# A change to a kernel

A Trainium2 kernel in raw Bass. Each change is traced through the code before it is run; then its result is given, and at the end why.

## The inputs

From the reference program:

~~~python
D_MODEL = 1024
BATCH = 1
SEQ = 256
DEPTH = 2
N_MIXERS = 2
N_RWKV_LAYERS = (DEPTH + 1) // 2
N_GMLP_LAYERS = DEPTH // 2
N_MEM = 256
RWKV_HEAD = 64
RWKV_HEADS = D_MODEL // RWKV_HEAD
LORA_DECAY = 64
LORA_AAA = 64
LORA_GATE = 160
GN_EPS = 64e-5
GMLP_CHUNK = 128
GMLP_WIDTH = 2 * D_MODEL
GMLP_GROUP_DIM = 128
GMLP_GROUPS = GMLP_WIDTH // GMLP_GROUP_DIM
XATTN_HEADS = 4
XATTN_HEAD_DIM = D_MODEL // XATTN_HEADS
D_FF = 2816
RMS_EPS = 1e-6
N_A_LAYERS = DEPTH // 2
N_B_LAYERS = DEPTH - N_A_LAYERS
A_HEADS = 8
A_KEY_DIM = 128
A_VAL_DIM = D_MODEL // A_HEADS
A_FORGET_DIM = A_HEADS * A_KEY_DIM
A_VAL_WIDTH = A_HEADS * A_VAL_DIM
A_IN_WIDTH = 2 * A_FORGET_DIM + 2 * A_VAL_WIDTH
A_CHUNK = 64
B_WINDOWS = (128, 512, 2048)
B_DILATIONS = (1, 4, 16)
B_GROUPS = 3
B_HEADS = 16
B_HEAD_DIM = D_MODEL // B_HEADS
B_QKV_WIDTH = B_GROUPS * B_HEADS * B_HEAD_DIM
B_BLOCK = 128
NUM_BUCKETS = 32
MAX_DISTANCE = 2048
EPS = 1e-6
_drawn_inputs = setup_inputs
def setup_inputs(seed=0):
    out = dict(first_inputs(seed))
    for name, value in second_inputs(seed + 1).items():
        if name != "x":
            out[name + "_2"] = value
    return out
def setup_inputs(seed=0):
    import zlib
    import numpy as np
    out = dict(_drawn_inputs(seed))
    spreads = {}
    factors = {'mem_norm': 4.624,
     'xattn_norm': 7.285,
     'rwkv_w1': 3.633,
     'rwkv_w2': 3.595,
     'rwkv_k_k': 2.846,
     'rwkv_ln_b': 6.795,
     'gmlp_v_norm': 5.664,
     'k_gain_2': 4.108,
     'b_q_gain_2': 3.857}
    for name, (base, spread) in spreads.items():
        noise = np.random.default_rng([zlib.crc32(name.encode()), seed]).standard_normal(out[name].shape)
        drawn = base * np.exp(spread * noise) if base else spread * noise
        out[name] = __import__('jax').numpy.asarray(drawn.astype(out[name].dtype))
    for name, factor in factors.items():
        out[name] = (out[name] * factor).astype(out[name].dtype)
    return out
~~~

## The kernel

This version passes the check below. Parts that the changes do not touch are left out, as marked.

~~~python
from contextlib import ExitStack
import math
import numpy as np
import concourse.bass as bass
from concourse import mybir
F32 = mybir.dt.float32
F32R = mybir.dt.float32r
I32 = mybir.dt.int32
ALU = mybir.AluOpType
ACT = mybir.ActivationFunctionType
AX = mybir.AxisListType
P = 128
T = 256
D = 1024
NC = D // P
F = 2816
FC = F // P
RING = 4
ENTRY_BANKS = (6, 7)
WIDE = FC // 2
EPS = 1e-6
KB = 1024
# ... lines 23 to 25 left out
    def done(self, ins, label):
        ins.then_inc(self.sem, 1)
        self.n += 1
        self.counts[label] = self.n
    def wait(self, eng, label):
        eng.wait_ge(self.sem, self.counts.get(label, 1))
# ... lines 32 to 38 left out
    at, out = 0, {}
# ... lines 40 to 54 left out
HEAD = 64
GROUPS = 3
# ... lines 57 to 72 left out
def column_masks():
    low = (np.arange(P) < CHUNK).astype(np.float32)
    cols = [low, 1 - low, -low, low - 1, np.full(P, EPS), np.full(P, 64e-5), np.ones(P),
# ... lines 76 to 122 left out
    base, row = 0, {8: 0, WIDE: 0}
    for s in out:
        s.base, s.row = base, row[s.width]
# ... lines 126 to 162 left out
        self.hi = sb("hi", [P, RING, WIDE * P], F32R)
        self.lo = sb("lo", [P, RING, WIDE * P], F32R)
# ... lines 165 to 170 left out
        self.cols = sb("cols", [P, ONE_HOT + 15])
        self.masks = sb("masks", [P, len(MASKS), P])
        self.sel = sb("sel", [P, NC * 16])
        self.base = -(-nc.sbuf_base // 64) * 64
# ... lines 175 to 183 left out
        self.RKV = self.at("RKV", 84 * KB, [P, T])
# ... lines 185 to 195 left out
        self.bank = [ctx.enter_context(nc.psum_tensor(f"bank{b}", [P, 512], F32)) for b in range(8)]
        self.ident, self.ones, self.head_ones = self.mask("identity"), self.mask("ones"), self.mask("head_ones")
        self.landed = [sem(f"slab_landed{q}") for q in range(RING)]
        self.hi_ready = sem("hi_ready")
        self.lo_ready = sem("lo_ready")
        self.slab_used = sem("slab_used")
        self.banks_freed = sem("banks_freed")
# ... lines 203 to 223 left out
        self.pe_done = Steps(sem("mixer_products"), counts.setdefault("mixer_products", {}))
        self.act_done = Steps(sem("mixer_activations"), counts.setdefault("mixer_activations", {}))
        self.dve_done = Steps(sem("mixer_vectors"), counts.setdefault("mixer_vectors", {}))
        self.pool_done = Steps(sem("mixer_pool"), counts.setdefault("mixer_pool", {}))
        self.loads_before = 0
    def at(self, name, offset, shape, dt=F32):
        size = 4 * int(np.prod(shape[1:]))
        assert offset + size <= self.limit, (name, offset, size, self.limit)
        return self.nc.alloc_sbuf_tensor_at(name, shape, dt, offset=self.base + offset)
# ... lines 233 to 239 left out
class Shared:
# ... lines 241 to 292 left out
        for cols in (slice(0, T - 64), slice(T - 64, T)):
            pe.matmul(out[:, cols], wh, xl[:, cols], start=False, stop=False)
    def pe_slab(self, pe, s, bank, moving, ready=None, chunks=range(NC), first=True, whole=True, spare=3, parted=False):
        k, q = self.k, s % RING
        pe.wait_ge(k.lo_ready, s + 1)
        pe.wait_ge(k.banks_freed, RING + s + 1 - spare)
        out = bank[:, :T]
        for kc in chunks:
            if ready:
                ready(kc)
            xh, xl = moving(kc)
            wh, wl = (w[:, q, kc * P:(kc + 1) * P] for w in (k.hi, k.lo))
            last = kc == NC - 1
            pe.matmul(out, wh, xh, start=first and kc == 0, stop=False)
            if parted and kc == 3:
                self.pe_parted(pe, out, wh, xl)
            else:
                pe.matmul(out, wh, xl, start=False, stop=False)
            mm = pe.matmul(out, wl, xh, start=False, stop=last)
        if whole:
            mm.then_inc(k.slab_used, 1)
    def pe_keep_awake(self, pe, n, weights, moving=None):
# ... lines 315 to 335 left out
    def pe_stage(self, pe, st, moving, ready, between=None, after_first=None, rest=False, chunks_first=False, pair=False, entry=False):
        k = self.k
        def first_pair(middle):
            for chunks in (range(st.width - 1), range(st.width - 1, st.width)):
                if chunks.start and middle:
                    middle()
                for q in range(2):
# ... lines 343 to 346 left out
                    for kc in chunks:
                        ready(0, kc)
                        xh, xl = moving(0, kc)
                        wh, wl = (w[:, q, kc * P:(kc + 1) * P] for w in (k.hi, k.lo))
# ... lines 351 to 355 left out
        def body(i, skip=0, parted=False):
            for q in range(skip, RING):
# ... lines 358 to 362 left out
                for kc in range(st.width):
# ... lines 364 to 366 left out
                    wh, wl = (w[:, q, kc * P:(kc + 1) * P] for w in (k.hi, k.lo))
# ... lines 368 to 375 left out
        def by_chunks():
            for kc in range(st.width):
                ready(0, kc)
                for q in range(RING):
# ... lines 380 to 383 left out
                    wh, wl = (w[:, q, kc * P:(kc + 1) * P] for w in (k.hi, k.lo))
# ... lines 385 to 457 left out
    def prep(self, eng, e, src, gain, c, split=True, square=True, wait=None):
        k, twice = self.k, gain == "final_norm"
        ns, nq = self.split_n[e] + c, self.square_n[e] + c
        scale = k.both_gains[:, c:c + 1] if twice else k.v1(gain, c)
# ... lines 462 to 571 left out
    def norm_twice(self, eng, e, then=None):
# ... lines 573 to 579 left out
        elif e == "act":
            eng.wait_ge(k.ss_ready, n + 1)
            eng.wait_ge(k.rstd_ready, n)
            eng.activation(k.STD[:], k.bank[4][:, :T], ACT.Sqrt, bias=k.both_gains[:, NC:NC + 1], scale=1.0 / D).then_inc(k.std_ready, 1)
            eng.activation(k.FSTD[:], k.bank[4][:, T:], ACT.Sqrt, bias=k.col(C_EPS), scale=1.0 / D).then_inc(k.fstd_ready, 1)
# ... lines 585 to 598 left out
    def norm_exp(self, eng, e):
        k, n = self.k, self.norm_n[e]
        if e == "act":
            eng.wait_ge(k.ss_ready, n + 1)
            eng.activation(k.STD[:], k.bank[4][:, :T], ACT.Ln, bias=k.col(C_EPS), scale=1.0 / D).then_inc(k.std_ready, 1)
            eng.wait_ge(k.std_ready, n + 1)
            eng.activation(k.R[:], k.STD[:], ACT.Exp, scale=-0.5).then_inc(k.rstd_ready, 1)
        self.norm_n[e] += 1
class FeedForward:
    def __init__(self, sh, name, order, nxt, keys_next=False, keys_now=False, normed_twice=False):
        self.sh, self.k, self.n, self.next_gain = sh, sh.k, order, nxt
# ... lines 610 to 614 left out
        sh, k = self.sh, self.k
# ... lines 616 to 621 left out
        done = 2 + FC * self.n
# ... lines 623 to 625 left out
    def act(self, act):
        sh, k, st = self.sh, self.k, self.st_in
# ... lines 628 to 630 left out
        def body(i, ahead, split_before=False):
            for j in range(2):
# ... lines 633 to 642 left out
                act.activation(k.Ah[:, bass.ds(m, 1), :].rearrange("p a t -> p (a t)"), k.act32[:, j, :],
                               ACT.Copy).then_inc(k.ah_ready, 1)
# ... lines 645 to 650 left out
    def dve(self, dve):
        sh, k, st = self.sh, self.k, self.st_in
# ... lines 653 to 661 left out
        def body(i, ahead, split_before=False, entry_banks=False):
            for j in range(2):
# ... lines 664 to 666 left out
                dve.wait_ge(k.slab_used, s + 1)
# ... lines 668 to 671 left out
                dve.wait_ge(k.slab_used, s + 2)
                dve.wait_ge(k.a_ready, g + 1)
                dve.tensor_tensor(k.up[:, j, :], up_bank[:, :T], k.R[:], ALU.mult).then_inc(k.banks_freed, 2)
                dve.wait_ge(k.silu_done, g + 3)
                dve.wait_ge(k.banks_freed, RING + s + 2)
# ... lines 677 to 682 left out
                dve.tensor_tensor(k.Al[:, bass.ds(m, 1), :].rearrange("p a t -> p (a t)"), k.act32[:, j, :],
                                  k.Ah[:, bass.ds(m, 1), :].rearrange("p a t -> p (a t)").bitcast(F32),
                                  ALU.subtract).then_inc(k.al_ready, 1)
# ... lines 686 to 694 left out
class Memory:
    def __init__(self, sh):
        self.sh, self.k, self.st = sh, sh.k, sh.stage["mem_kv"]
        k = sh.k
        self.M = k.at("mem_x", 88 * KB, [P, NC, T])
        self.VT = k.at("mem_vt", k.A0 + 8 * KB, [P, NC, T])
    def pe_half(self, pe, i):
        sh, k, n = self.sh, self.k, self.sh.split_n["pe"]
        s, half = i // 2, i % 2
        sh.pe_slab(pe, self.st.base + s, k.bank[s], lambda kc: (k.Hh[:, kc, :], k.Hl[:, kc, :]),
                   (lambda kc: pe.wait_ge(k.h_lo, n + kc + 1)) if s == 0 else None, chunks=range(4 * half, 4 * half + 4),
                   first=half == 0, whole=half == 1, spare=RING)
    def pe_rest(self, pe):
        sh = self.sh
        sh.split_n["pe"] += NC
        sh.pe_stage_h(pe, self.st, rest=True)
    def pe_values(self, pe):
        k = self.k
        for b in range(4):
            pe.wait_ge(k.banks_freed, RING + self.st.base + NC + 2 * b + 2)
            for j in range(4):
                c, half = 2 * b + j // 2, j % 2
                ins = pe.transpose(k.bank[4 + b][:, j * P:(j + 1) * P], self.VT[:, c, half * P:(half + 1) * P], k.ident)
            k.pe_done.done(ins, f"mem.vt{b}")
# ... lines 719 to 731 left out
    def dve_slab(self, dve, s):
        sh, k, st = self.sh, self.k, self.st
        at, q = st.base + s, s % RING
# ... lines 735 to 737 left out
        dve.wait_ge(k.slab_used, at + 1)
        dve.tensor_tensor(out, k.bank[q][:, :T], k.R[:], ALU.mult).then_inc(k.banks_freed, 1)
        sh.dve_lo(dve, at + RING, q, st.width if s + RING < st.slabs else st.ahead)
    def act_values(self, act):
        k = self.k
        for b in range(4):
            k.pe_done.wait(act, f"mem.vt{b}")
            src = k.bank[4 + b][:].rearrange("p (c h j) -> p c h j", c=2, h=2)
            dst = k.memv[:, :, 2 * b * P:(2 * b + 2) * P].rearrange("p h (c j) -> p c h j", c=2)
            k.act_done.done(act.activation(dst, src, ACT.Copy), f"mem.v{b}")
class CrossAttention:
    HEADS, DH = 4, 256
    def __init__(self, sh, name, nxt):
        self.sh, self.k, self.name, self.next_gain = sh, sh.k, name, nxt
# ... lines 752 to 760 left out
    def pe(self, pe):
        sh, k, n = self.sh, self.k, self.name
        sh.pe_first_stage(pe, self.sq)
        def scores(h):
            pe.wait_ge(k.banks_freed, RING + self.sq.base + 2 * h + 2)
# ... lines 766 to 805 left out
        sh, k, n = self.sh, self.k, self.name
# ... lines 807 to 830 left out
        sh, k, n = self.sh, self.k, self.name
# ... lines 832 to 858 left out
class GatedMlp:
    G = 16
    def __init__(self, sh, name, nxt):
        self.sh, self.k, self.next_gain = sh, sh.k, nxt
# ... lines 863 to 867 left out
        self.VT = k.at("gVT", a + 32 * KB, [P, 2 * self.G, P])
# ... lines 869 to 878 left out
    def pe(self, pe):
        sh, k, G = self.sh, self.k, self.G
        sh.pe_first_stage(pe, self.uv, pair=True)
        def slab(s):
            sh.pe_slab(pe, self.uv.base + s, k.bank[s % RING], lambda kc: (k.Hh[:, kc, :], k.Hl[:, kc, :]), spare=RING, parted=s == 2)
# ... lines 884 to 887 left out
        def turn(b):
            k.dve_done.wait(pe, f"g.vn{2 * b + 1}")
            if b >= 2:
                k.act_done.wait(pe, f"g.vt{b - 2}")
# ... lines 892 to 895 left out
        def mix(b):
            k.act_done.wait(pe, f"g.vt{b}")
# ... lines 898 to 920 left out
    def act(self, act):
        sh, k, st, G = self.sh, self.k, self.uv, self.G
# ... lines 923 to 928 left out
        def gelu(s):
            act.wait_ge(k.banks_freed, RING + st.base + s + 1)
# ... lines 931 to 941 left out
        def turned(b):
            k.pe_done.wait(act, f"g.vt{b}")
# ... lines 944 to 966 left out
    def dve(self, dve):
        sh, k, st, G = self.sh, self.k, self.uv, self.G
        sh.norm(dve, "dve")
        dve.wait_ge(k.rstd_ready, sh.norm_n["dve"])
        def slab(s):
            dve.wait_ge(k.slab_used, st.base + s + 1)
            dve.wait_ge(k.gelu_done, s + 1)
            dve.tensor_tensor(self.TMP[:, s % RING, :], k.bank[s % RING][:, :T], k.R[:], ALU.mult).then_inc(k.banks_freed, 1)
            sh.dve_lo(dve, st.base + s + RING, s % RING, 8)
# ... lines 976 to 983 left out
        def scale(g):
# ... lines 985 to 1028 left out
class Hgrn2:
    H = 8
    def __init__(self, sh, name, nxt):
        self.sh, self.k, self.next_gain = sh, sh.k, nxt
# ... lines 1033 to 1035 left out
        self.Q, self.CUM, self.K, self.V, self.G = (big(n, a + 8 * KB * j) for j, n in enumerate(("Q", "CUM", "K", "V", "G")))
        self.VT = k.at("hVT", a + 40 * KB, [P, 2, D])
# ... lines 1038 to 1049 left out
    def subtract(self, eng, done, n):
# ... lines 1051 to 1065 left out
    def pe(self, pe):
        sh, k, H = self.sh, self.k, self.H
# ... lines 1068 to 1071 left out
        def gram(n):
# ... lines 1073 to 1086 left out
            for b in range(self.quarters(n)):
                if n == 0:
                    k.act_done.wait(pe, f"h.vt{b}")
                elif n == 1:
                    k.dve_done.wait(pe, f"h.take0.{b}")
                elif n == 2:
                    pe.wait_ge(k.banks_freed, RING + g + NC)
# ... lines 1094 to 1099 left out
        def turn_values():
            pe.wait_ge(k.banks_freed, RING + g)
# ... lines 1102 to 1138 left out
    def act(self, act):
        sh, k, H = self.sh, self.k, self.H
# ... lines 1141 to 1146 left out
        def silu(i, q):
            act.wait_ge(k.banks_freed, RING + st.base + RING * i + q + 1)
# ... lines 1149 to 1170 left out
        sh.act_stage(act, st, silu, split_first=True)
        sh.act_stage(act, sh.stage["hgrn_f"])
        act.wait_ge(k.banks_freed, RING + sh.stage["hgrn_f"].base + NC)
# ... lines 1174 to 1187 left out
        for j in range(NC):
            split("g", j)
            if j == 1:
                for b in range(4):
                    k.pe_done.wait(act, f"h.vt{b}")
# ... lines 1193 to 1198 left out
        act.wait_ge(k.banks_freed, RING + sh.stage["hgrn_g"].base + NC)
# ... lines 1200 to 1219 left out
    def dve(self, dve):
        sh, k, H, C = self.sh, self.k, self.H, self.C
        def d(ins, label):
            k.dve_done.done(ins, label)
            k.dve_done.wait(dve, label)
# ... lines 1225 to 1238 left out
        def multiply(n):
# ... lines 1240 to 1242 left out
            else:
                b = 1 << s
                a, q, kk = (x[:].rearrange("p c (n b) -> p (c n) b", b=2 * b) for x in (a, self.Q, self.K))
# ... lines 1246 to 1271 left out
        def slab(x, dst, j):
            s = sh.stage[f"hgrn_{x}"].base + j
            dve.wait_ge(k.slab_used, s + 1)
            dve.tensor_tensor(dst[:, j, :], k.bank[s % RING][:, :T], k.R[:], ALU.mult).then_inc(k.banks_freed, 1)
            sh.dve_lo(dve, s + RING, s % RING, 8)
# ... lines 1277 to 1337 left out
class Dilated:
    FIRST, ORDER = (tuple((x, g) for x in order for g in ((2, 0, 1) if x == "v" else range(GROUPS))) for order in ("kqv", "qkv"))
    def __init__(self, sh, name, nxt):
        self.sh, self.k, self.next_gain = sh, sh.k, nxt
        k, a = sh.k, sh.k.A0
        nc = k.nc
        self.base = sh.stage["dil_k0"].base
# ... lines 1345 to 1353 stand in the diff
        self.RQ = k.at("dRQ", a + 37 * KB + 64, [P, 2, 2, GROUPS, 2])
        self.GG = k.at("dGG", a + 37 * KB + 192, [P, GROUPS])
        self.RR = k.at("dRR", a + 38 * KB, [P, T])
        self.RC = k.at("dRC", a + 39 * KB, [P, 2, 2])
        self.B = [k.at(f"dB{z}", (86 + 6 * z) * KB, [P, 2, GROUPS, T]) for z in range(2)]
        self.BT = k.at("dBT", 98 * KB, [BUCKETS + GROUPS, REACH])
        self.BL = k.at("dBL", 99 * KB + 512, [BUCKETS + GROUPS, 48])
# ... lines 1361 to 1369 left out
    def slab(self, c, x, g):
        return self.base + 9 * c + self.order(c).index((x, g))
    def bank(self, s):
        c, i = divmod(s - self.base, 9)
        return self.k.bank[(8 * c + min(i, 7)) % 3]
    def spare(self, c, i):
# ... lines 1376 to 1387 left out
    def sp(self, sp):
        sh, k = self.sh, self.k
        for c in range(NC):
            for x, g in self.order(c):
                s = self.slab(c, x, g)
                sp.wait_ge(k.lo_ready, s - (RING - 1))
                sh.sp_slab(sp, s % RING, sh.stage[f"dil_{x}{g}"].row + c)
    def pe(self, pe):
        sh, k = self.sh, self.k
        n = sh.split_n["pe"]
        sh.split_n["pe"] += NC
        for c in range(NC):
            for i, (x, g) in enumerate(self.order(c)):
                s = self.slab(c, x, g)
# ... lines 1402 to 1413 stand in the diff
                if c == 0 and i == 1:
                    sh.norm(pe, "pe")
# ... lines 1416 to 1419 left out
                if i - (2 if c else 4) in range(GROUPS):
                    self.pe_query_sums(pe, c, i - (2 if c else 4))
                if c == 0 and i == 4:
                    for half in range(2):
                        ins = pe.matmul(k.bank[7][:, 12 + 2 * half:14 + 2 * half], k.RKV[:, half * P:(half + 1) * P],
                                        k.ident[:, 0:2], start=True, stop=True)
# ... lines 1426 to 1429 left out
                    self.pe_transposes(pe, c - 1, 0)
                if c and i == 6:
# ... lines 1432 to 1437 stand in the diff
        s, last = self.so.base, NC - 1
# ... lines 1439 to 1445 stand in the diff
        sh.pe_slab(pe, s, k.bank[0], moving, ready, chunks=late, first=False, whole=False)
        self.pe_transposes(pe, last, 1)
        for m in range(1, 4):
            sh.pe_slab(pe, s + m, k.bank[m], moving, chunks=late, first=False, whole=False, spare=RING)
# ... lines 1450 to 1452 left out
        for m in range(4):
            sh.pe_slab(pe, s + m, k.bank[m], moving, ready, chunks=range(last - 1, last), first=False, whole=False, spare=RING)
        for m in range(4):
            sh.pe_slab(pe, s + m, k.bank[m], moving, ready, chunks=range(last, NC), first=False, spare=RING)
        for m in range(4, NC):
# ... lines 1458 to 1490 stand in the diff
        if g == 0 and c >= 2:
            k.dve_done.wait(pe, f"d.ol{c - 2}")
        for half in range(2):
            at = 2 * (GROUPS * half + g)
# ... lines 1495 to 1515 left out
    def pe_transposes(self, pe, c, half):
# ... lines 1517 to 1522 left out
        for n, (b, j) in enumerate(places):
            ins = pe.transpose(k.bank[b][:, j * P:(j + 1) * P], self.S[:, n // per_head, 3 * half + n % per_head, :], k.ident)
# ... lines 1525 to 1531 stand in the diff
        n = GROUPS * (half + 1)
        for j in range(n):
            g, key_half = (j // 2, j % 2) if half else (j, 0)
            for e in range(2):
                f = slice(e * HEAD, (e + 1) * HEAD)
                ins = pe.matmul(k.bank[7][f, half * P:(half + 1) * P], self.VT[:, key_half, g, f],
                                self.PT[:, self.block(half, e, j), :], start=j == 0, stop=j == n - 1, skip_group_check=True)
        k.pe_done.done(ins, f"d.o{c}.{half}")
    def act(self, act):
        sh, k = self.sh, self.k
# ... lines 1542 to 1544 left out
        for c in range(NC):
            for i, (x, g) in enumerate(self.order(c)):
                s = self.slab(c, x, g)
# ... lines 1548 to 1556 stand in the diff
                    k.act_done.wait(act, "d.bias")
                    act.dma_start(self.bias, self.BR[:]).then_inc(k.mixer_stores, 16)
                    sh.norm(act, "act")
                    act.preload_act_table_set("natural_log_exp_and_others")
                    act.wait_ge(k.rstd_ready, sh.norm_n["act"])
                    d(act.activation(self.RR[:], k.R[:, ::-1], ACT.Copy), "d.rr")
# ... lines 1563 to 1574 left out
                    self.act_probabilities(act, c - 1, 1)
                if i == (4 if c else 6):
                    self.act_query_scales(act, c)
# ... lines 1578 to 1586 stand in the diff
                    self.act_key_scales(act, c)
        last = NC - 1
        self.act_exp(act, last, 1)
# ... lines 1590 to 1594 left out
    def act_load(self, act, c):
# ... lines 1596 to 1598 left out
        for e in range(2):
            src = bass.AP(self.bias.tensor, (2 * c + e) * REACH, [[1, P], [16 * REACH, GROUPS], [1, T]])
            act.dma_start(self.B[c % 2][:, e], src).then_inc(k.pair_loaded[c % 2], 16)
    def act_squares(self, act, c, g):
        k = self.k
        act.wait_ge(k.banks_freed, RING + self.slab(c, "q", g) + 1)
# ... lines 1605 to 1610 stand in the diff
        eps = k.col(C_EPS)
        k.act_done.done(act.activation(self.RK[:, :2, :].rearrange("p g t -> p (g t)"), k.bank[5][:], ACT.Ln, bias=eps,
                                       scale=1.0 / HEAD), f"d.lk{c}")
        k.act_done.done(act.activation(self.RK[:, 2, :], k.bank[6][:, :T], ACT.Ln, bias=eps, scale=1.0 / HEAD), f"d.lk{c}")
        k.act_done.wait(act, f"d.lk{c}")
        k.act_done.done(act.activation(self.RK[:], self.RK[:], ACT.Exp, scale=-0.5), f"d.rk{c}")
    def act_query_scales(self, act, c):
        k = self.k
        k.pe_done.wait(act, f"d.qs{c}.{GROUPS - 1}")
        r = self.RQ[:, c % 2].rearrange("p h g e -> p (h g e)")
# ... lines 1621 to 1640 stand in the diff
        for e in range(2):
            s = self.S[:, e, 3 * half:3 + 6 * half, :]
# ... lines 1643 to 1645 left out
        k, at = self.k, self.block(half, 0, 0)
# ... lines 1647 to 1659 left out
    def dve(self, dve):
        sh, k = self.sh, self.k
        d = lambda ins, label: k.dve_done.done(ins, label)
        kg, qg = (k.vec[:, COL[n]:COL[n] + GROUPS] for n in ("k_gain", "q_gain"))
        d(dve.scalar_tensor_tensor(self.GG[:], kg, HEAD ** -0.5, qg, ALU.mult, ALU.mult), "d.gg")
        for c in range(NC):
            z = c % 2
            for i, (x, g) in enumerate(self.order(c)):
                s = self.slab(c, x, g)
                if c == 0 and x == "q" and g == 0:
                    k.act_done.wait(dve, "d.rr")
                if x != "v":
                    dve.wait_ge(k.slab_used, s + 1)
                    bank = self.bank(s)[:, :T]
                    if x == "k":
                        ins = dve.tensor_tensor(self.K[z][:, g, :], bank, k.RKV[:], ALU.mult)
                    else:
                        ins = dve.tensor_tensor(self.Q[z][:, g, :], bank[:, ::-1], self.RR[:], ALU.mult)
                    ins.then_inc(k.banks_freed, 1)
# ... lines 1679 to 1684 stand in the diff
                    self.dve_heads(dve, c - 1)
                if i == 8:
# ... lines 1687 to 1742 left out
class Rwkv7:
# ... lines 1744 to 1749 left out
        self.sh, self.k, self.next_gain = sh, sh.k, nxt
# ... lines 1751 to 1759 left out
        self.R, self.K, self.V, self.SIG, self.A, self.G = (big(n, kb) for n, kb in
            (("R", 72), ("K", 80), ("V", 48), ("SIG", 88), ("A", 96), ("G", 56)))
# ... lines 1762 to 1789 left out
        self.VT = [k.at(f"rVT{z}", (s + 16 * z + 12) * KB, [P, 2, P]) for z in range(2)]
# ... lines 1791 to 1808 left out
    def pe(self, pe):
        sh, k, st = self.sh, self.k, self.st
# ... lines 1811 to 1813 left out
        def project(x, between=None):
            hi, lo = self.split[x]
            sh.pe_stage(pe, st[x], lambda kg, kc: (hi[:, kc, :], lo[:, kc, :]),
                        lambda kg, kc: k.dve_done.wait(pe, f"r.rlo{kc}" if x == "r" else f"r.{x}lo"), between,
# ... lines 1818 to 1829 left out
        for x, bank, cols in (("g", 7, slice(0, P)), ("h", 4, slice(P, 2 * P))):
# ... lines 1831 to 1861 left out
        hi, lo = self.split["k"]
# ... lines 1863 to 1896 left out
    def pe_values(self, pe, n):
        k, sh, base = self.k, self.sh, self.st["v"].base
        hi, lo = self.split["v"]
        def part(s, half):
            if s == 0:
                k.dve_done.wait(pe, "r.vlo")
            if half != 1:
                if s == 3:
                    k.dve_done.wait(pe, "r.g1a0")
                elif s == 4:
                    k.dve_done.wait(pe, "r.g2b0")
                elif s == 5:
                    k.dve_done.wait(pe, "r.g1b0")
                elif s == 6:
                    k.act_done.wait(pe, "r.t20")
                elif s == 7:
                    k.act_done.wait(pe, "r.t10")
            chunks = range(NC) if half is None else range(4 * half, 4 * half + 4)
            sh.pe_slab(pe, base + s, k.bank[self.VALUE_BANKS[s]], lambda kc: (hi[:, kc, :], lo[:, kc, :]), chunks=chunks,
                       first=half != 1, whole=half != 0, spare=2 if s == 2 else RING)
        if n == -1:
            return {f"v{s}": (lambda s=s: part(s, None)) for s in (0, 1, 2)}
        if n == 0:
            return {f"v{s}{'ab'[h]}": (lambda s=s, h=h: part(s, h)) for s in (3, 4, 5, 6, 7) for h in range(2)}
        return {}
    def pe_memory(self, pe, n):
        k, sh, c = self.k, self.sh, NC - 1
# ... lines 1924 to 1971 left out
    def pe_before(self, pe, c):
        k, z, AR = self.k, c % 2, self.ar(c)
        def l():
# ... lines 1975 to 1977 left out
            elif c:
                k.dve_done.wait(pe, "r.max2")
                k.dve_done.wait(pe, "r.g2b0")
                pe.wait_ge(k.banks_freed, RING + self.st["v"].base + 5)
# ... lines 1982 to 1996 left out
        def g1():
            if c == 0:
                pe.wait_ge(k.banks_freed, RING + self.st["v"].base)
            elif c == 1:
                pe.wait_ge(k.banks_freed, RING + self.st["v"].base + 6)
            k.pool_done.wait(pe, f"r.B{c}")
# ... lines 2003 to 2008 left out
        def t1():
            if c >= 2:
                k.dve_done.wait(pe, f"r.ys{c - 2}")
            elif c:
                k.act_done.wait(pe, "r.t10")
                pe.wait_ge(k.banks_freed, RING + self.st["v"].base + 8)
            else:
                pe.wait_ge(k.banks_freed, RING + self.st["v"].base + 1)
# ... lines 2017 to 2020 left out
        def t2():
            if c >= 2:
                k.dve_done.wait(pe, f"r.ht{c - 2}")
            elif c:
                k.act_done.wait(pe, "r.t20")
                pe.wait_ge(k.banks_freed, RING + self.st["v"].base + 7)
# ... lines 2027 to 2039 left out
    def cols(self, t, r, u, b, side):
# ... lines 2041 to 2043 left out
    def pe_invert(self, pe, c):
        k, z = self.k, c % 2
        D, DT, LN = self.D[z], self.DT[z], self.LN[z]
        steps = {}
        units = [(en, hf, i) for en in range(2) for hf in range(2) for i in range(2)]
        for lv in range(1, self.LEVELS + 1):
            def product(out, left, right):
                return pe.matmul(out, left, right, start=True, stop=True, skip_group_check=True)
            def e(lv=lv):
                if lv == 1:
                    if c == 0:
                        pe.wait_ge(k.banks_freed, RING + self.st["v"].base + 3)
                    k.pool_done.wait(pe, f"r.d{c}")
# ... lines 2057 to 2079 left out
    def pe_after(self, pe, c):
        k, z, AR = self.k, c % 2, self.ar(c)
        AX, VT, BKT, LN, MQ = self.AX[z], self.VT[z], self.BKT[z], self.LN[z], self.MQ[z]
# ... lines 2083 to 2174 left out
    def act(self, act):
        sh, k, st = self.sh, self.k, self.st
# ... lines 2177 to 2216 left out
        for s in range(NC):
            self.act_high(act, "k", s)
            if s == 1:
                act.wait_ge(k.banks_freed, RING + st["k"].base + 1)
# ... lines 2221 to 2236 left out
    def act_keys(self, act, p):
        k = self.k
        d = lambda ins, label: k.act_done.done(ins, label)
        if p:
            k.pool_done.wait(act, f"r.B{p - 1}")
# ... lines 2242 to 2246 left out
        base = self.st[x].base
        self.sh.act_hi(act, base + s + RING, s % RING, 8, (base + s) // RING + 1)
    def act_decays(self, act, p):
# ... lines 2250 to 2252 left out
        if p:
            k.pool_done.wait(act, f"r.B{p - 1}")
# ... lines 2255 to 2264 left out
    def act_round(self, act, n):
# ... lines 2266 to 2268 left out
        after, before, pre, post = 0 <= a < NC, 0 <= b < NC, p < NC, 0 <= o < NC
# ... lines 2270 to 2277 left out
        if n == NC - 2:
            k.pool_done.wait(act, f"r.B{NC - 1}")
# ... lines 2280 to 2329 left out
        if post:
            k.pool_done.wait(act, f"r.yg{o}")
# ... lines 2332 to 2340 left out
    def dve(self, dve):
        sh, k, st = self.sh, self.k, self.st
        def d(ins, label):
            k.dve_done.done(ins, label)
# ... lines 2345 to 2366 left out
        def low(x, src):
            for half in range(2):
                sl = slice(4 * half, 4 * half + 4)
                k.act_done.wait(dve, f"r.{x}hi{half}")
# ... lines 2371 to 2406 left out
    def dve_round(self, dve, n):
# ... lines 2408 to 2421 left out
        if n == NC - 2:
            self.k.pool_done.wait(dve, f"r.B{NC - 1}")
# ... lines 2424 to 2448 left out
    def dve_slab(self, dve, x, s):
        k = self.k
        dve.wait_ge(k.slab_used, self.st[x].base + s + 1)
        bank, out = (s % RING, self.K) if x == "k" else (self.VALUE_BANKS[s], self.V)
        dve.tensor_copy(out[:, s, :], k.bank[bank][:, :T]).then_inc(k.banks_freed, 1)
# ... lines 2454 to 2494 left out
    def dve_before(self, dve, c):
# ... lines 2496 to 2502 left out
        def gram(kind, e, bank):
            def step():
                k.pe_done.wait(dve, f"r.g{kind}{c}")
                if c == 0:
                    k.pool_done.wait(dve, "r.diag")
# ... lines 2508 to 2572 left out
    def pool(self, pool):
        sh, k, st = self.sh, self.k, self.st
        d = lambda ins, label: k.pool_done.done(ins, label)
        k.dve_done.wait(pool, "r.vlo")
        k.act_done.wait(pool, "r.l211")
        pool.wait_ge(k.mixer_loads, self.loads)
        for lv in range(self.LEVELS):
            d(pool.memset(self.E[lv][:], 0.0), "r.zero")
        d(pool.memset(self.PPX[:, :, 0:1], 1.0), "r.zero")
        k.pool_done.wait(pool, "r.zero")
        for i in range(2):
            r = self.rows(i)
            d(pool.tensor_copy(self.LOWC[r], self.LOWER[r, :, i * 32:(i + 1) * 32]), "r.diag")
            for j, name in enumerate(("pair0", "pair0_lower", "identity")):
                d(pool.tensor_copy(self.DIAG[r, j, :], k.masks[r, MASKS.index(name), r]), "r.diag")
        k.pool_done.wait(pool, "r.diag")
        for n in range(-2, NC + 2):
            self.pool_round(pool, n)
    def pool_round(self, pool, n):
        k = self.k
        b, p, o = n + 1, n + 2, n - 2
        def d(ins, label):
            k.pool_done.done(ins, label)
            k.pool_done.wait(pool, label)
        def chunks(t):
# ... lines 2598 to 2614 left out
        def inverses():
# ... lines 2616 to 2624 left out
            k.pool_done.wait(pool, f"r.dm{b}")
# ... lines 2626 to 2655 left out
def program(nc, io, blocks, counts):
    with ExitStack() as ctx:
        k = Resources(nc, ctx, io, counts)
        sh = Shared(k, blocks)
# ... lines 2660 to 2662 left out
        sh.memory = memory
# ... lines 2664 to 2666 left out
        def _(sp):
# ... lines 2668 to 2670 left out
            for st in sh.stages:
# ... lines 2672 to 2681 left out
                elif not (st.name.startswith("dil_") and st.name != "dil_o"):
                    sh.sp_stage(sp, st)
            sp.wait_ge(k.banks_freed, RING + sh.n_slabs)
            for c in range(0, NC, 2):
                sp.dma_start(io["out"][:, c:c + 2, :], k.X[:, c:c + 2, :]).then_inc(k.out_stored, 16)
            sp.wait_ge(k.out_stored, 16 * (NC // 2))
# ... lines 2688 to 2694 stand in the diff
            act.dma_start(k.vec[:], io["vec"]).then_inc(k.gains_loaded, 16)
            act.dma_start(k.masks[:, :2, :], io["masks"][:, :2, :]).then_inc(k.norm_constants_loaded, 16)
            act.dma_start(k.cols[:], io["cols"]).then_inc(k.norm_constants_loaded, 16)
# ... lines 2698 to 2714 left out
        def _(dve):
            dve.sem_inc(k.banks_freed, RING)
            dve.sem_inc(k.silu_done, 2)
            dve.sem_inc(k.a_ready, 2)
            dve.sem_inc(k.al_ready, 2)
            dve.sem_inc(k.gelu_done, RING)
# ... lines 2721 to 2827 left out
~~~

## The check

Each version is built for the chip and then run in the instruction-level simulator with its race detector on. The run must end, and the outputs must be finite and agree with the reference within bounds. A version can fail by a data race, a semaphore race, a deadlock, NaN or inf, wrong values, a read of memory that it has not written, or a refusal by the build. The simulator fills memory that was never written with NaN and refuses most reads of bytes that still belong to an earlier tile.

## Change 1, to the kernel above

~~~diff
--- before.py
+++ after.py
@@ -1345,9 +1345,14 @@
         self.so = sh.stage["dil_o"]
         self.K = [k.at(f"dK{z}", a + 3 * z * KB, [P, GROUPS, T]) for z in range(2)]
         self.RK = k.at("dRK", a + 6 * KB, [P, GROUPS, T])
-        self.KSQ = k.at("dKSQ", a + 9 * KB, [P, GROUPS, T])
+        self.KSQh = k.at("dKSQh", a + 9 * KB, [P, 2, T], F32R)
+        self.KSQ = k.at("dKSQ", a + 11 * KB, [P, T])
+        self.KSQl = k.at("dKSQl", a + 39 * KB + 512, [P, 2, T], F32R)
+        self.KK = k.at("dKK", a + 41 * KB + 512, [P, T])
+        self.HO = k.at("dHO", a + 42 * KB + 512, [P, P], F32R)
         self.Q = [k.at(f"dQ{z}", a + (12 + 3 * z) * KB, [P, GROUPS, T]) for z in range(2)]
         self.QSQ = k.at("dQSQ", a + 18 * KB, [P, GROUPS, T])
+        self.VF = k.at("dVF", a + 21 * KB, [P, T])
         self.VT = k.at("dVT", a + 24 * KB, [P, 2, GROUPS, P])
         self.S = k.at("dS", a + 27 * KB, [P, 2, 9, P])
         self.st = k.at("dst", a + 37 * KB, [P, 4, 2, 2])
@@ -1402,12 +1407,11 @@
                 if x == "q":
                     sh.pe_slab(pe, s, self.bank(s), lambda kc: (k.Hh[:, kc, :], k.Hl[:, kc, :]),
                                (lambda kc: pe.wait_ge(k.h_lo, n + kc + 1)) if c == g == 0 else None, spare=self.spare(c, i))
-                elif x == "v":
-                    if i < 8:
-                        self.pe_value_slabs(pe, s, 1 if i == 6 else 2)
-                else:
+                elif i < 7:
                     sh.pe_slab(pe, s, self.bank(s), lambda kc: (k.Kh[:, kc, :], k.Kl[:, kc, :]),
                                (lambda kc: pe.wait_ge(k.kv_lo, kc + 1)) if c == i == 0 else None, spare=self.spare(c, i))
+                elif i == 7:
+                    self.pe_value_slabs(pe, s)
                 if c == 0 and i == 0:
                     pe.wait_ge(k.mixer_loads, self.loads)
                     k.pe_done.done(pe.matmul(k.bank[7][:48, :REACH], self.BL[:], self.BT[:], start=True, stop=True), "d.bias")
@@ -1432,6 +1436,7 @@
                     self.pe_output(pe, c - 1, 1)
                     self.pe_output(pe, c - 1, 0)
                 if i == 8:
+                    self.pe_values(pe, c)
                     self.pe_scores(pe, c, 1)
         moving = lambda kc: (self.Oh[:, kc, :], self.Ol[:, kc, :])
         ready = lambda kc: k.dve_done.wait(pe, f"d.ol{kc}")
@@ -1439,7 +1444,7 @@
         early, late = range(last - 2), range(last - 2, last - 1)
         sh.pe_slab(pe, s + 1, k.bank[1], moving, ready, chunks=early, whole=False, spare=5)
         self.pe_scores(pe, last, 0)
-        sh.pe_slab(pe, s + 2, k.bank[2], moving, chunks=early, whole=False, spare=5)
+        sh.pe_slab(pe, s + 2, k.bank[2], moving, chunks=early, whole=False, spare=3)
         sh.pe_slab(pe, s, k.bank[0], moving, chunks=early, whole=False, spare=1)
         k.dve_done.wait(pe, f"d.add{last}.1")
         sh.pe_slab(pe, s + 3, k.bank[3], moving, chunks=early, whole=False, spare=RING)
@@ -1458,33 +1463,36 @@
             sh.pe_slab(pe, s + m, k.bank[m % RING], moving, spare=RING)
     def pe_key_sums(self, pe, c):
         k = self.k
-        k.act_done.wait(pe, f"d.ksq{c}")
+        k.act_done.wait(pe, f"d.ksq{c}.2")
         if c:
             k.act_done.wait(pe, f"d.pt{c - 1}.1")
-        for g in range(GROUPS):
-            out = k.bank[5][:, g * T:(g + 1) * T] if g < 2 else k.bank[6][:, :T]
-            ins = pe.matmul(out, k.head_ones, self.KSQ[:, g, :], start=True, stop=True)
+        pe.matmul(k.bank[6][:, :T], k.head_ones, self.KSQ[:], start=True, stop=True)
+        for g in range(2):
+            out = k.bank[5][:, g * T:(g + 1) * T]
+            k.pool_done.wait(pe, f"d.ksl{c}.{g}")
+            pe.matmul(out, self.HO[:], self.KSQh[:, g, :], start=True, stop=False)
+            ins = pe.matmul(out, self.HO[:], self.KSQl[:, g, :], start=False, stop=True)
         k.pe_done.done(ins, f"d.ks{c}")
-    def value_columns(self, w, s, n, kc):
-        q, cols = s % RING, slice(kc * P, (kc + 1) * P)
-        if n == 1:
-            return w[:, q, cols]
-        return w[:, q:q + 2, cols] if q < RING - 1 else w[:, ::1 - RING, cols]
-    def pe_value_slabs(self, pe, s, n):
-        k = self.k
-        pe.wait_ge(k.lo_ready, s + n)
+    def pe_value_slabs(self, pe, s):
+        k, q = self.k, s % RING
+        pe.wait_ge(k.lo_ready, s + 2)
         pe.wait_ge(k.banks_freed, RING + s - 2)
         for kc in range(NC):
-            wh, wl = (self.value_columns(w, s, n, kc) for w in (k.hi, k.lo))
+            cols = slice(kc * P, (kc + 1) * P)
+            wh, wl = (w[:, q:q + 2, cols] if q < RING - 1 else w[:, ::1 - RING, cols] for w in (k.hi, k.lo))
             for half in range(2):
-                out = self.bank(s)[:, half * n * P:(half + 1) * n * P]
-                if n == 2:
-                    out = out.rearrange("p (g f) -> p g f", g=2)
+                out = self.bank(s)[:, half * T:(half + 1) * T].rearrange("p (g f) -> p g f", g=2)
                 xh, xl = (x[:, kc, half * P:(half + 1) * P] for x in (k.Kh, k.Kl))
                 pe.matmul(out, xh, wh, start=kc == half == 0, stop=False, skip_group_check=True)
                 pe.matmul(out, xh, wl, start=False, stop=False, skip_group_check=True)
                 ins = pe.matmul(out, xl, wh, start=False, stop=kc == NC - 1, skip_group_check=True)
-        ins.then_inc(k.slab_used, n)
+        ins.then_inc(k.slab_used, 2)
+    def pe_values(self, pe, c):
+        k, bank = self.k, self.bank(self.base + 9 * c + 6)
+        k.dve_done.wait(pe, f"d.v{c}")
+        for half in range(2):
+            ins = pe.transpose(bank[:, T + half * P:T + (half + 1) * P], self.VF[:, half * P:(half + 1) * P], k.ident)
+        k.pe_done.done(ins, f"d.vt{c}")
     def pe_query_sums(self, pe, c, g):
         k = self.k
         k.act_done.wait(pe, f"d.qsq{c}.{g}")
@@ -1525,7 +1533,7 @@
         k.pe_done.done(ins, f"d.t{c}.{half}")
     def pe_output(self, pe, c, half):
         k = self.k
-        k.act_done.wait(pe, f"d.vt{c}.2")
+        k.act_done.wait(pe, f"d.vt{c}")
         k.act_done.wait(pe, f"d.pt{c}.{half}")
         if c < NC - 1:
             k.act_done.wait(pe, f"d.lq{c + 1}")
@@ -1548,9 +1556,12 @@
                 if c and i == 7:
                     self.act_heads(act, c - 1)
                 if i == 7:
-                    self.act_values(act, c, 1)
-                    self.act_values(act, c, 2)
+                    self.act_values(act, c)
                 sh.act_hi(act, s + RING, s % RING, 8, s // RING + 1)
+                if i == 8:
+                    self.act_last_values(act, c)
+                if x == "k":
+                    self.act_key_squares(act, c, g)
                 if c == 0 and i == 1:
                     k.pe_done.wait(act, "d.bias")
                     d(act.activation(self.BR[:], k.bank[7][:48, :REACH], ACT.Copy), "d.bias")
@@ -1578,9 +1589,6 @@
                 if c == 0 and i == 6:
                     k.pe_done.wait(act, "d.rc")
                     d(act.activation(self.RC[:].rearrange("p h n -> p (h n)"), k.bank[7][:, 12:16], ACT.Copy), "d.rc")
-                if i == (5 if c else 2):
-                    k.dve_done.wait(act, f"d.kraw{c}")
-                    d(act.activation(self.KSQ[:], self.K[c % 2][:], ACT.Square), f"d.ksq{c}")
                 if c and i == 5:
                     self.act_probabilities(act, c - 1, 0)
                 if i == (6 if c else 3):
@@ -1605,6 +1613,28 @@
         if c:
             k.pe_done.wait(act, f"d.qs{c - 1}.{g}")
         k.act_done.done(act.activation(self.QSQ[:, g, :], self.Q[c % 2][:, g, :], ACT.Square), f"d.qsq{c}.{g}")
+    def act_key_squares(self, act, c, g):
+        k = self.k
+        act.wait_ge(k.banks_freed, RING + self.slab(c, "k", g) + 1)
+        out = self.KSQh[:, g, :] if g < 2 else self.KSQ[:]
+        k.act_done.done(act.activation(out, self.K[c % 2][:, g, :], ACT.Square), f"d.ksq{c}.{g}")
+    def pool(self, pool):
+        k = self.k
+        for c in range(NC):
+            for g in range(2):
+                pool.wait_ge(k.banks_freed, RING + self.slab(c, "k", g) + 1)
+                if c == g == 0:
+                    k.pool_done.done(pool.tensor_copy(self.HO[:], k.head_ones), "d.ho")
+                if c and g == 0:
+                    k.pe_done.wait(pool, f"d.ks{c - 1}")
+                x = self.K[c % 2][:, g, :]
+                if c or g:
+                    k.pool_done.wait(pool, f"d.ksl{c}.{g - 1}" if g else f"d.ksl{c - 1}.1")
+                k.pool_done.done(pool.tensor_tensor(self.KK[:], x, x, ALU.mult), f"d.kk{c}.{g}")
+                k.act_done.wait(pool, f"d.ksq{c}.{g}")
+                k.pool_done.wait(pool, f"d.kk{c}.{g}")
+                k.pool_done.done(pool.tensor_tensor(self.KSQl[:, g, :], self.KK[:], self.KSQh[:, g, :].bitcast(F32), ALU.subtract),
+                                 f"d.ksl{c}.{g}")
     def act_key_scales(self, act, c):
         k = self.k
         k.pe_done.wait(act, f"d.ks{c}")
@@ -1621,20 +1651,26 @@
         k.act_done.done(act.activation(r, k.bank[7][:, :12], ACT.Ln, bias=k.col(C_EPS), scale=1.0 / HEAD), f"d.lq{c}")
         k.act_done.wait(act, f"d.lq{c}")
         k.act_done.done(act.activation(r, r, ACT.Exp, scale=-0.5), f"d.rq{c}")
-    def act_values(self, act, c, n):
-        k, s = self.k, self.base + 9 * c + 5 + n
-        act.wait_ge(k.slab_used, s + n)
-        act.wait_ge(k.banks_freed, RING + s)
+    def act_values(self, act, c):
+        k, s = self.k, self.base + 9 * c + 7
+        act.wait_ge(k.slab_used, s + 2)
         if c:
             k.pe_done.wait(act, f"d.o{c - 1}.0")
         else:
             k.act_done.wait(act, "d.rc")
         for half in range(2):
-            out = self.VT[:, half, 2, :] if n == 1 else self.VT[:, half, :2, :].rearrange("p g f -> p (g f)")
-            ins = act.activation(out, self.bank(s)[:, half * n * P:(half + 1) * n * P], ACT.Copy, scale=self.RC[:, half, 0:1])
-            k.act_done.done(ins, f"d.vt{c}.{n}")
-        k.act_done.wait(act, f"d.vt{c}.{n}")
-        act.sem_inc(k.banks_freed, n)
+            ins = act.activation(self.VT[:, half, :2, :].rearrange("p g f -> p (g f)"), self.bank(s)[:, half * T:(half + 1) * T],
+                                 ACT.Copy, scale=self.RC[:, half, 0:1])
+            k.act_done.done(ins, f"d.vp{c}")
+    def act_last_values(self, act, c):
+        k = self.k
+        k.pe_done.wait(act, f"d.vt{c}")
+        bank = self.bank(self.base + 9 * c + 6)
+        ins = act.activation(self.VT[:, :, 2, :], bank[:, T:].rearrange("p (h f) -> p h f", h=2), ACT.Copy)
+        k.act_done.done(ins, f"d.vt{c}")
+        k.act_done.wait(act, f"d.vt{c}")
+        act.wait_ge(k.banks_freed, RING + self.base + 9 * c + 6)
+        act.sem_inc(k.banks_freed, 3)
     def act_exp(self, act, c, half):
         k = self.k
         k.dve_done.wait(act, f"d.nmax{c}.{half}")
@@ -1679,6 +1715,9 @@
                     if g == GROUPS - 1:
                         dve.wait_ge(k.banks_freed, RING + s + 1)
                         d(dve.engine_nop(), {"k": f"d.kraw{c}", "q": f"d.qraw{c}"}[x])
+                elif i == 6:
+                    dve.wait_ge(k.slab_used, s + 1)
+                    d(dve.tensor_tensor(self.VF[:], self.bank(s)[:, :T], k.RKV[:], ALU.mult), f"d.v{c}")
                 if i == (7 if c else 4):
                     self.dve_keys(dve, c)
                 if c and i == 7:
@@ -2688,7 +2727,7 @@
         @block.gpsimd
         def _(pool):
             for b in body:
-                if isinstance(b, Rwkv7):
+                if isinstance(b, (Rwkv7, Dilated)):
                     b.pool(pool)
         @block.scalar
         def _(act):
~~~

### Trace

**1. Hunks in order.**
- Constructor: KSQ splits into KSQh (F32R, a+9 KB), KSQ (one group, a+11 KB) and KSQl (a+39.5 KB). KK (a+41.5 KB), HO (a+42.5 KB) and VF (a+21 KB) are new.
- PE loop: i=6 becomes an ordinary `pe_slab`. i=7 does the value pair, and i=8 adds `pe_values`.
- Tail: `spare=5` becomes 3 for bank 2.
- `pe_key_sums`: two groups as F32R hi/lo products, one as fp32. It waits on the Pool.
- `pe_value_slabs`: pair only.
- `pe_output`: waits `d.vt{c}`.
- ACT: key squares per group, `act_values` for the pair, and `act_last_values` with `sem_inc(k.banks_freed, 3)`.
- Pool: a new program, called for `Dilated`.
- DVE: VF written at i=6.

**2. Space of the new buffers.** KSQh is 2·256·4 = 2 KB, 9 to 11. KSQ is 11 to 12, then Q starts at 12. QSQ is 18 to 21, VF 21 to 22, VT 24 to 27. RC is 16 bytes at 39 KB. KSQl is 39.5 to 41.5, KK 41.5 to 42.5, HO 42.5 to 43. No other printed buffer of `Dilated` overlaps these. Lines 1361 to 1369, which place the rest, are left out.

**3. Value math for group 2.** `pe_slab` gives features by tokens in `bank[:, :T]`, as for k. VF multiplies by RKV along tokens, as K does. The two transposes give tokens by features in columns T+half·128. ACT copies `p (h f)` into `VT[:, :, 2, :]` with no scale. RC held the same token factor as a column, so dropping it is right.

**4. Does the transpose overwrite anything in its bank?** For c=0 the slab sits in bank 6%3=0, the pair in 7%3=1. For c=3 they are 30%3=0 and 31%3=1; for c=7, 62%3=2 and 63%3=0. The PE writes columns T.. only after `k.dve_done.wait(pe, f"d.v{c}")`, so the DVE read is over, with no bank collision. The slab's accumulation has already stopped, so cleared written-bits cost nothing.

**5. VF reuse.** DVE writes VF for c+1 after `slab_used` reaches slab 6 of c+1. The PE increments that behind the transposes of c, and by the Trainium skill's TensorE page matmuls complete in program order. Closed.

**6. Pair slabs.** s=base+9c+7. The bank was last used by slab 4 (8c+4 ≡ 8c+7 mod 3). The wait `RING + s - 2` is RING+base+9c+5, slab 4 freed. ACT waits `slab_used` s+2. VT reuse is held by `d.o{c-1}.0`, issued by PE at i=6, before the pair. No cycle there.

**7. Key squares.** ACT waits `banks_freed` ≥ RING+slab+1, after DVE wrote that K group. For c=0 the slabs are 0, 1, 2; for c=3, base+27+3..5; for c=7, base+63+3..5. KSQh and KSQ are rewritten for c+1 only after ACT passed `d.ks{c}` in `act_key_scales`. `d.ks{c}` follows both `ksl` waits, so the Pool's KSQh reads are over as well.

**8. Pool chain.** c=0: counted from the start of `Dilated`'s Pool program, HO is count 1, kk0 2, ksl0 3, kk1 4, ksl1 5. kk1 waits for 3 before rewriting KK; ksl waits for its kk and for ACT's `ksq`. For c=1, `d.ks0` precedes the KSQl rewrite, and kk waits for 5. The last trip is alike. PE's first HO read waits for 3, which needs all three increments. The Pool touches SBUF only. KSQh, KSQl and HO are all written as F32R by their producers. KK minus KSQh gives the low part. Later scaling of K waits on `d.rk`, if line order in `dve_keys` holds; its body is left out.

**9. Banks 5 and 6.** Group 0's product closes before group 1's `start=True` clears the bank's bits. Bank 6 is closed by one product. The `d.pt{c-1}.1` wait remains.

**10. Can the increment of 3 be confused with DVE's?** DVE raises `banks_freed` to 9c+6 (relative to RING+base), and ACT waits for 9c+6 and adds 3. Then DVE's evacuation of slab (c+1, 0) adds 1. Formerly ACT's increments stood at i=7 before `act_hi`, hence before the hi work that DVE's lo step takes up. Now `act_last_values` stands after `act_hi` at i=8, so that order no longer covers it. What orders it is the PE's wait before slab (c+1, 0). With a spare of 3 it is 9c+9+1−3 = 9c+7, reachable only through ACT's 3, and all is ordered. With 4 it is 9c+6, and DVE could add its 1 first, so that a wait for 9c+7 on slab 1 could be met by the wrong increment. `spare` is in lines 1376 to 1387, left out, so the printed lines establish no fault.

**11. Tail.** With so.base at base+72, slab 1 on bank 1 waits 74−5 = 69, slab 5 of c=7 freed. Slab 2 on bank 2 waits 75−3 = 72, after ACT read the transposes. Slab 0 on bank 0 waits 73−1 = 72. Each fits its bank's last reader.

**12. Cycles.** PE at i=8 needs `d.v{c}` from DVE's i=6; DVE needs slab 6, issued before. ACT at i=8 needs `d.vt{c}`, which needs only that. ACT's earlier waits at i=3 and 4 for DVE evacuations could meet a hidden DVE wait; no printed line shows one. At i=5 the old `kraw` wait stood before `act_probabilities` too.

**13. Weighing.** The riskiest new access is the reuse of slab 6's bank and its +3 on `banks_freed`. For bytes, the PE's later wait for 9c+7 or more closes it, provided DVE's next evacuation stays behind ACT. The tail was adjusted from 5 to 3 in the same spirit. No certain fault appears in the printed lines, so a pass is forecast, with a semaphore race as the main alternative.

Verdict before the run: it passes the check (chance of passing: 62 in 100).

### Result

The version failed with a semaphore race.

~~~text
SemaphoreRace: DVE (I-10148) increments semaphore 107:banks_freed from 601 to 602 and is not ordered after PE (I-24390)'s wait for it >= 599, which can be met by Activation (I-5282) (incremented it to 601) and also by this update: on hardware the wait may pass after either.
~~~

## Trying a fix

Step 10 found this. 598 is its 9c+6, 599 slab 1's 9c+7 wait, 601 ACT's `sem_inc(k.banks_freed, 3)`, 602 DVE freeing slab (c+1, 0); the hidden spare is likely 4. DVE's increment must follow ACT's; a DVE wait leaves the PE's spares alone.

~~~diff
--- before.py
+++ after.py
@@ -1707,4 +1707,6 @@
                 if x != "v":
                     dve.wait_ge(k.slab_used, s + 1)
+                    if c and i == 0:
+                        dve.wait_ge(k.banks_freed, RING + s)
                     bank = self.bank(s)[:, :T]
                     if x == "k":
~~~

For slab (c+1, 0) the new wait is RING+base+9c+9, which only ACT's 3 can reach, so DVE's 1 comes after every increment counted by slab 1's wait. ACT's 3 needs `d.vt{c}` and DVE's work up to slab 5 and VF, all earlier, so no printed cycle arises. The tail already waits for 72. Left-out placements and `dve_keys` could still hide a second fault, but a pass is likely. Chance of passing: 82 in 100.

The patched version passed the check.

The pass confirms that ordering DVE's increment behind ACT's 3 removes the reported race; the patched version was not run on a chip. The patch cures the fault and keeps the whole change. It gives up the overlap of DVE's evacuation of slab (c+1, 0) with ACT's copy of the last values. The spare of 4, and with it the reading of 599 as slab 1's wait, remains a guess at left-out lines; the patch does not depend on it. The printed lines show no second place to mend.

## Why change 1 failed

The deciding rule concerns a wait for at least a count: an increment that the wait did not count and that could also meet it must be ordered after the wait or after the increments that it counted. DVE's increment was ordered after neither. Before the change, ACT's increments at i=7 preceded its `act_hi`, and DVE's lo step likely waited on that.

With a spare of 4, a chip would be exposed. Slab (c+1, 1) uses bank (8c+9)%3, the bank of slab 6, where ACT reads the transposes. The columns differ, but the Trainium skill's PSUM page says that a TensorE write and a ScalarE read on one bank and quadrant at once collide, whatever the columns. That timing was not run on a chip.

The trace in hindsight. Step 10 wrote down the failing order ("With 4 it is 9c+6, and DVE could add its 1 first") and then dropped it because `spare` is not printed. Step 13 said that "the PE's later wait for 9c+7 or more closes it, provided DVE's next evacuation stays behind ACT", and forecast a pass without establishing that proviso. The proviso did not hold until the patched version supplied it.

The printed `bank` gives the reuse. Slab (c+1, 0) takes slab 5's bank, so 9c+6 suffices for it, a spare of 4. Slab (c+1, 1) takes slab 6's bank and needs 9c+7, again 4. Step 4 computed banks only within one c and did not ask which slab next takes the transposes' bank. That question would have made the spare of 4 the case to expect.

To carry over. When an engine's increments on a counter shared with another engine are merged and moved later, check that the other engine's next increment is ordered behind them or behind every wait that counts them and that it could also meet, and work out from the bank rotation which wait each count must protect.
